# A change to a kernel

A Trainium2 kernel in raw Bass for eight cores. Each change is traced through the code before it is run; then its result is given, and at the end why.

## The reference

~~~python
import jax, jax.numpy as jnp
from jax import lax
import numpy as np
D_MODEL = 1024
BATCH = 32
SEQ = 2048
DEPTH = 1
DEC_BATCH = 8
DEC_SEQ = 2048
PAST_LEN = 128
MLA_HEADS = 8
QK_NOPE = 128
QK_ROPE = 64
QK_HEAD = QK_NOPE + QK_ROPE
V_HEAD = 128
Q_LORA = 256
KV_LORA = 256
ROPE_THETA = 10000.0
Q_BLOCK = 128
CONV_DIM = 512
CONV_WIDTH = 31
D_FF = 4 * D_MODEL
EPS = 1e-6
IN_COLS = Q_LORA + KV_LORA + QK_ROPE + 2 * CONV_DIM + 2 * D_MODEL
SPLITS = [Q_LORA, Q_LORA + KV_LORA, Q_LORA + KV_LORA + QK_ROPE, Q_LORA + KV_LORA + QK_ROPE + 2 * CONV_DIM]
kernel_name = "gated_mla_conformer_encoder"
def rms_norm(x, g):
    xf = x.astype(jnp.float32)
    y = xf * lax.rsqrt(jnp.mean(xf * xf, axis=-1, keepdims=True) + EPS)
    return (y * g.astype(jnp.float32)).astype(x.dtype)
def layer_norm(x, g, b):
    xf = x.astype(jnp.float32)
    mu = jnp.mean(xf, axis=-1, keepdims=True)
    xc = xf - mu
    var = jnp.mean(xc * xc, axis=-1, keepdims=True)
    y = xc * lax.rsqrt(var + EPS) * g.astype(jnp.float32) + b.astype(jnp.float32)
    return y.astype(x.dtype)
def rope_tables(seq_len):
    inv_freq = 1.0 / (ROPE_THETA ** (jnp.arange(0, QK_ROPE, 2, dtype=jnp.float32) / QK_ROPE))
    pos = jnp.arange(seq_len, dtype=jnp.float32)
    ang = pos[:, None] * inv_freq[None, :]
    ang = jnp.concatenate([ang, ang], axis=-1)
    return jnp.cos(ang), jnp.sin(ang)
def apply_rope(x, cos, sin):
    xf = x.astype(jnp.float32)
    x1, x2 = jnp.split(xf, 2, axis=-1)
    rot = jnp.concatenate([-x2, x1], axis=-1)
    return (xf * cos[None, :, None, :] + rot * sin[None, :, None, :]).astype(x.dtype)
def blocked_attention(q, k, v):
    b, s, h, dqk = q.shape
    n_blk = s // Q_BLOCK
    qb = q.reshape(b, n_blk, Q_BLOCK, h, dqk).transpose(1, 0, 2, 3, 4)
    scale = QK_HEAD ** -0.5
    def one_block(q_blk):
        sc = jnp.einsum('bqhd,bkhd->bhqk', q_blk, k, preferred_element_type=jnp.float32) * scale
        p = jax.nn.softmax(sc, axis=-1).astype(v.dtype)
        return jnp.einsum('bhqk,bkhv->bqhv', p, v)
    out = lax.map(one_block, qb)
    return out.transpose(1, 0, 2, 3, 4).reshape(b, s, h, v.shape[-1])
def encoder_layer(x, g_mix, w_in, g_q_lat, w_uq, g_kv_lat, w_ukv, g_qk_q, g_qk_k,
                  w_o_attn, w_dw, b_dw, g_conv_ln, b_conv_ln, w_o_conv, w_out,
                  g_ffn, w_ff1, w_ff2):
    b, s, _ = x.shape
    h = rms_norm(x, g_mix)
    proj = h @ w_in
    q_lat, kv_lat, k_pe, conv_in, gate_in = jnp.split(proj, SPLITS, axis=-1)
    cos, sin = rope_tables(s)
    q = (rms_norm(q_lat, g_q_lat) @ w_uq).reshape(b, s, MLA_HEADS, QK_HEAD)
    kv = (rms_norm(kv_lat, g_kv_lat) @ w_ukv).reshape(b, s, MLA_HEADS, QK_NOPE + V_HEAD)
    k_nope, v = jnp.split(kv, [QK_NOPE], axis=-1)
    k_pe_h = jnp.broadcast_to(k_pe[:, :, None, :], (b, s, MLA_HEADS, QK_ROPE))
    k = jnp.concatenate([k_nope, k_pe_h], axis=-1)
    q = rms_norm(q, g_qk_q)
    k = rms_norm(k, g_qk_k)
    q = jnp.concatenate([q[..., :QK_NOPE], apply_rope(q[..., QK_NOPE:], cos, sin)], axis=-1)
    k = jnp.concatenate([k[..., :QK_NOPE], apply_rope(k[..., QK_NOPE:], cos, sin)], axis=-1)
    attn = blocked_attention(q, k, v).reshape(b, s, MLA_HEADS * V_HEAD)
    attn_out = attn @ w_o_attn
    a, gt = jnp.split(conv_in, 2, axis=-1)
    u = a * jax.nn.sigmoid(gt)
    u = lax.conv_general_dilated(
        u, w_dw, window_strides=(1,),
        padding=[(CONV_WIDTH // 2, CONV_WIDTH // 2)],
        dimension_numbers=('NWC', 'WIO', 'NWC'),
        feature_group_count=CONV_DIM) + b_dw
    u = jax.nn.silu(layer_norm(u, g_conv_ln, b_conv_ln))
    conv_out = u @ w_o_conv
    gate_a, gate_c = jnp.split(jax.nn.sigmoid(gate_in), 2, axis=-1)
    x = x + (gate_a * attn_out + gate_c * conv_out) @ w_out
    hf = rms_norm(x, g_ffn)
    x = x + jnp.square(jax.nn.relu(hf @ w_ff1)) @ w_ff2
    return x
def setup_inputs(seed: int = 0) -> dict:
    key = jax.random.key(seed)
    ks = jax.random.split(key, 20)
    def w(k, shape, fan_in):
        return jax.random.normal(k, shape, jnp.float32) * (fan_in ** -0.5)
    def gain(k, shape):
        return 1.0 + 0.05 * jax.random.normal(k, shape, jnp.float32)
    def bias(k, shape):
        return 0.01 * jax.random.normal(k, shape, jnp.float32)
    L = DEPTH
    return {
        "x_prompt": jax.random.normal(ks[0], (BATCH, SEQ, D_MODEL), jnp.float32),
        "x_sample": jax.random.normal(ks[1], (DEC_BATCH, DEC_SEQ, D_MODEL), jnp.float32),
        "g_mix": gain(ks[2], (L, D_MODEL)),
        "w_in": w(ks[3], (L, D_MODEL, IN_COLS), D_MODEL),
        "g_q_lat": gain(ks[4], (L, Q_LORA)),
        "w_uq": w(ks[5], (L, Q_LORA, MLA_HEADS * QK_HEAD), Q_LORA),
        "g_kv_lat": gain(ks[6], (L, KV_LORA)),
        "w_ukv": w(ks[7], (L, KV_LORA, MLA_HEADS * (QK_NOPE + V_HEAD)), KV_LORA),
        "g_qk_q": gain(ks[8], (L, QK_HEAD)),
        "g_qk_k": gain(ks[9], (L, QK_HEAD)),
        "w_o_attn": w(ks[10], (L, MLA_HEADS * V_HEAD, D_MODEL), MLA_HEADS * V_HEAD),
        "w_dw": w(ks[11], (L, CONV_WIDTH, 1, CONV_DIM), CONV_WIDTH),
        "b_dw": bias(ks[12], (L, CONV_DIM)),
        "g_conv_ln": gain(ks[13], (L, CONV_DIM)),
        "b_conv_ln": bias(ks[14], (L, CONV_DIM)),
        "w_o_conv": w(ks[15], (L, CONV_DIM, D_MODEL), CONV_DIM),
        "w_out": w(ks[16], (L, D_MODEL, D_MODEL), D_MODEL),
        "g_ffn": gain(ks[17], (L, D_MODEL)),
        "w_ff1": w(ks[18], (L, D_MODEL, D_FF), D_MODEL),
        "w_ff2": w(ks[19], (L, D_FF, D_MODEL), D_FF),
    }
def reference(x_prompt, x_sample, g_mix, w_in, g_q_lat, w_uq, g_kv_lat, w_ukv, g_qk_q, g_qk_k,
              w_o_attn, w_dw, b_dw, g_conv_ln, b_conv_ln, w_o_conv, w_out, g_ffn, w_ff1, w_ff2):
    y_prompt = x_prompt
    y_sample = x_sample
    for l in range(DEPTH):
        params = (g_mix[l], w_in[l], g_q_lat[l], w_uq[l], g_kv_lat[l], w_ukv[l], g_qk_q[l], g_qk_k[l],
                  w_o_attn[l], w_dw[l], b_dw[l], g_conv_ln[l], b_conv_ln[l], w_o_conv[l], w_out[l],
                  g_ffn[l], w_ff1[l], w_ff2[l])
        y_prompt = encoder_layer(y_prompt, *params)
        y_sample = encoder_layer(y_sample, *params)
    return (y_prompt, y_sample)
~~~

## The kernel

This version passes the check below. Parts that the changes do not touch are left out, as marked.

~~~python
import numpy as np
from contextlib import ExitStack
import concourse.bass as bass
import concourse.mybir as mybir
from concourse.bass_utils import run_bass_kernel_spmd
F32 = mybir.dt.float32
BF16 = mybir.dt.bfloat16
AF = mybir.ActivationFunctionType
ALU = mybir.AluOpType
D = 1024
H = 8
QKH = 192
# ... lines 13 to 19 left out
QB = 512
# ... lines 21 to 25 left out
class Op:
    __slots__ = ("eng", "fn", "waits", "sig", "sigval", "dma_key", "dma_val")
class Sched:
# ... lines 29 to 78 left out
    def add(self, eng, fn, reads=(), writes=(), dma_key=None):
        op = Op()
        op.eng = eng
        op.fn = fn
        op.sig = False
        op.sigval = 0
        op.dma_key = dma_key
        op.dma_val = 0
        rregs = [g for g in (self.region(a) for a in reads) if g is not None]
        wregs = [g for g in (self.region(a) for a in writes) if g is not None]
        deps = {}
        for g in rregs:
            self._scan(g, False, deps, eng)
        for g in wregs:
            self._scan(g, True, deps, eng)
        waits = []
        for p, kind in deps.items():
            if p.dma_key is not None:
                waits.append(("dma", p.dma_key, 16 * self.dma_cnt[p.dma_key]))
            else:
                if p.eng == eng and eng == "pe":
                    continue
                p.sig = True
                waits.append(("eng", p))
        op.waits = waits
        for g in rregs:
            self._record(g, op, False)
        for g in wregs:
            self._record(g, op, True)
        if dma_key is not None:
            self.dma_cnt[dma_key] = self.dma_cnt.get(dma_key, 0) + 1
            op.dma_val = 16 * self.dma_cnt[dma_key]
        self.streams[eng].append(op)
        self.nops += 1
        return op
# ... lines 114 to 119 left out
    def act(self, out, in_, func, scale=1.0, bias=0.0, accum=None):
        reads = [in_]
        if not isinstance(scale, (int, float)):
            reads.append(scale)
        if not isinstance(bias, (int, float)):
            reads.append(bias)
        writes = [out] + ([accum] if accum is not None else [])
        kw = {}
        if accum is not None:
            kw["accum_out"] = accum
        self.add("act", lambda e: e.activation(out=out, in_=in_, func=func, scale=scale, bias=bias, **kw),
                 reads=reads, writes=writes)
    def rsqrt(self, out, in_, scale, eps, mhalf):
        self.ts("dve", out, in_, scale, ALU.mult, eps, ALU.add)
        self.tt("pool", out, out, mhalf, ALU.pow)
    def ts(self, eng, out, in0, s1, op0, s2=None, op1=None):
        reads = [in0]
        if not isinstance(s1, (int, float)):
            reads.append(s1)
        if s2 is not None and not isinstance(s2, (int, float)):
            reads.append(s2)
        kw = {}
        if op1 is not None:
            kw["op1"] = op1
        self.add(eng, lambda e: e.tensor_scalar(out=out, in0=in0, scalar1=s1, scalar2=s2, op0=op0, **kw),
                 reads=reads, writes=[out])
    def tt(self, eng, out, in0, in1, op):
        self.add(eng, lambda e: e.tensor_tensor(out=out, in0=in0, in1=in1, op=op),
                 reads=[in0, in1], writes=[out])
    def stt(self, out, in0, scalar, in1, op0, op1):
        reads = [in0, in1]
        if not isinstance(scalar, (int, float)):
# ... lines 152 to 157 stand in the diff
        else:
            self.add(eng, lambda e: e.tensor_copy(out=out, in_=in_), reads=[in_], writes=[out])
    def memset(self, eng, out, val):
        self.add(eng, lambda e: e.memset(out, val), writes=[out])
    def dma(self, out, in_, key, reads=(), writes=(), slow=False, eng="sp"):
        kw = {"allow_slow_non_contiguous": True} if slow else {}
        self.add(eng, lambda e: e.dma_start(out=out, in_=in_, **kw), reads=reads, writes=writes, dma_key=key)
    def final_wait(self):
        op = Op()
        op.eng = "sp"
        op.fn = None
        op.sig = False
        op.sigval = 0
        op.dma_key = None
        op.dma_val = 0
        op.waits = [("dma", k, 16 * c) for k, c in self.dma_cnt.items()]
        self.streams["sp"].append(op)
    def emit(self):
        nc = self.nc
        es = self.es
        esem = {e: es.enter_context(nc.semaphore(f"{self.tag}_e_{e}")) for e in self.ENGS if e != "sp"}
        dsem = {}
        for i, k in enumerate(self.dma_cnt):
            dsem[k] = es.enter_context(nc.semaphore(f"{self.tag}_d{i}"))
        for e, ops in self.streams.items():
            n = 0
            for op in ops:
                if op.dma_key is None and op.sig:
                    n += 1
                    op.sigval = n
        def run(ename, eng):
            waited = {}
            for op in self.streams[ename]:
# ... lines 191 to 199 left out
                if op.fn is None:
                    continue
                inst = op.fn(eng)
# ... lines 203 to 222 left out
class BufPool:
    def __init__(self, items):
        self.free = list(items)
    def get(self):
        assert self.free, "buffer pool exhausted (emission-order bug)"
        return self.free.pop(0)
    def put(self, x):
        self.free.append(x)
    def take(self, x):
        for i, f in enumerate(self.free):
            if f is x:
                return self.free.pop(i)
        raise AssertionError("requested buffer not free (emission-order bug)")
class WStream:
    def __init__(self, sch, ring, units):
        self.sch = sch
# ... lines 239 to 245 left out
    def pump(self):
        while self.freeslots and self.next_load < len(self.units):
            s = self.freeslots.pop(0)
# ... lines 249 to 256 left out
        i = self.next_get
        self.next_get += 1
        assert i in self.loaded, "weight ring too small for simultaneous units"
        s = self.loaded[i]
        return (i, self.ring[:, s, :])
    def done(self, h):
        s = self.loaded.pop(h[0])
        self.freeslots.append(s)
        self.pump()
UNITS = ([("Q1", 2048), ("A1", 2560), ("A20", 4096), ("A21", 4096), ("A3", 4096), ("UQ", 3072)]
         + [("M%d" % c, 3584) for c in range(8)] + [("O%d" % h, 4096) for h in range(2)]
         + [("F%d_%d" % (q, u), 4096) for q in range(2) for u in range(4)]
         + [("G%d_%d" % (q, u), 4096) for q in range(2) for u in range(4)])
UOFF = {}
_o = 0
for _n, _c in UNITS:
    UOFF[_n] = _o
    _o += 128 * _c
WTOT = _o
NG = 34 + 4 * CW
class Flow:
    def __init__(self):
        self.T = 0.0
        self.heap = []
        self.flags = set()
        self.tick = None
    def later(self, dt, fn):
        due = self.T + dt
        k = len(self.heap)
        while k > 0 and self.heap[k - 1][0] > due:
            k -= 1
# ... lines 288 to 294 stand in the diff
    def get(self, pool):
        while not pool.free:
            self.pop()
        return pool.get()
    def take(self, pool, x):
        while not any(f is x for f in pool.free):
            self.pop()
        return pool.take(x)
    def run(self, cost, fn):
        if fn is not None:
            fn()
        self.T += cost
        while self.heap and self.heap[0][0] <= self.T:
            self.pop()
        if self.tick is not None:
            self.tick()
    def flush(self):
        while self.heap:
            self.pop()
    def merge(self, *streams):
        tot = [max(sum(c for c, _ in st), 1e-9) for st in streams]
        cum = [0.0] * len(streams)
        pos = [0] * len(streams)
        while True:
            best = None
            for k, st in enumerate(streams):
                if pos[k] < len(st):
                    f = cum[k] / tot[k]
                    if best is None or f < best[0]:
                        best = (f, k)
# ... lines 325 to 327 left out
            c, fn = streams[k][pos[k]]
            pos[k] += 1
            cum[k] += c
            self.run(c if fn is not None else 0.0, fn)
def build_program(nseq, S):
# ... lines 333 to 342 left out
    g_qk_q = din("g_qk_q", [QKH])
    g_qk_k = din("g_qk_k", [QKH])
# ... lines 345 to 357 left out
    with ExitStack() as es:
# ... lines 359 to 373 left out
        uact = sb("uact", [128, 4, QB], BF16)
        cacc = sb("cacc", [128, 4, QB], F32)
# ... lines 376 to 378 left out
        x1buf = sb("x1buf", [128, 4, 1024], F32)
        xn = sb("xn", [128, 2, 1024], BF16)
        W16 = sb("W16", [128, 4096 + 8 * 4 * VS], BF16)
        gm = sb("gm", [128, 4, QB], F32)
        xa = sb("xa", [128, 2, 1024], F32)
        xTA = sb("xTA", [128, 8, QB], BF16)
        latn = sb("latn", [128, 4, 256], BF16)
        latq = sb("latq", [128, 4, 256], BF16)
        latT = sb("latT", [128, 2, QB], BF16)
        krd = sb("krd", [128, 4, 128], BF16)
        ust = sb("ust", [128, 4, QB], BF16)
        qlst = sb("qlst", [128, 2, QB], BF16)
        tabsQ = sb("tabsQ", [128, 4, 2, 64], F32)
        tabsK = sb("tabsK", [128, 4, 2, 64], F32)
        th = sb("th", [128, 4, 128], F32)
        junk = sb("junk", [128, 1024], BF16)
        st = sb("st", [128, 320], F32)
        cst = sb("cst", [128, NG], F32)
        mhalf = sb("mhalf", [128, 16], F32)
        ident = sb("ident", [128, 128], BF16)
        identf = sb("identf", [128, 128], F32)
        psum = E(nc.psum_tensor("psum", [128, 8, 512], F32))
        gsb = gm[:, 0:2, :]
        mtmp = gm[:, 2:4, :]
        hT = W16[:, 0:8192].rearrange("p (k n) -> p k n", n=QB)
        mT = W16[:, 0:4096].rearrange("p (k n) -> p k n", n=QB)
        Kst = W16[:, 0:4096].rearrange("p (h n) -> p h n", n=QB)
        Vst = W16[:, 4096:4096 + 8 * 4 * VS].rearrange("p (h t n) -> p h t n", h=8, n=VS)
        lnT = lnaN[:, 0:1024].rearrange("p (a n) -> p a n", a=2)
        aN = lnaN[:, 1024:2048].rearrange("p (a t n) -> p a t n", a=2, n=128)
# ... lines 409 to 415 stand in the diff
        g_ffn = cst[:, 8:16]
        g_ql = cst[:, 16:18]
        g_kvl = cst[:, 18:20]
        gqn = cst[:, 20:21]
        gkn = cst[:, 21:22]
        gln = cst[:, 22:26]
        bln = cst[:, 26:30]
        bdw = cst[:, 30:34]
        wdc = cst[:, 34:34 + 4 * CW].rearrange("p (i j) -> p i j", i=4)
        ss4 = st[:, 0:4]
        ssA4 = st[:, 8:12]
        ssQA = st[:, 16:24]
        sskpe = st[:, 24:28]
        ssk = st[:, 32:64].rearrange("p (t h) -> p t h", h=8)
        zk = st[:, 64:96].rearrange("p (t h) -> p t h", h=8)
        ssq = st[:, 96:128].rearrange("p (t h) -> p t h", h=8)
        rq = st[:, 160:192].rearrange("p (t h) -> p t h", h=8)
        lsum = st[:, 192:196]
        lssq = st[:, 196:200]
        lmean = st[:, 200:204]
        lmsq = st[:, 204:208]
        lvar = st[:, 208:212]
        rcp = st[:, 240:248].rearrange("p (a t) -> p a t", a=2)
        rs4 = st[:, 256:260]
        rsA4 = st[:, 264:268]
        rsQA = st[:, 272:280]
        lrs = st[:, 288:292]
        sch = Sched(nc, es, "m")
        pbank = [psum[:, i, :] for i in range(8)]
        pa = BufPool(pbank[0:5])
# ... lines 446 to 452 left out
        uF = ([wu("%s%d_%d" % (f, q, u)) for q in range(2) for f in "FG" for u in range(4)])
# ... lines 454 to 467 left out
        stg_out = ([uact[:, 2 * k:2 * k + 2, :].rearrange("p k n -> p (k n)") for k in range(2)]
# ... lines 469 to 507 left out
        sch.dma(out=xa[:, 0, :], in_=x_d[0, 0:128, :], key=("xa", 0), writes=[xa[:, 0, :]])
        sch.dma(out=xa[:, 1, :], in_=x_d[0, 128:256, :], key=("xa", 1), writes=[xa[:, 1, :]])
        sch.dma(out=cst[:], in_=gpk, key="cst", writes=[cst[:]])
# ... lines 511 to 527 left out
            sch.dma(out=sU[p][:, :, S + 16:S + 32].rearrange("i p n -> p i n"), in_=zv, key="uz",
                    reads=[krd[:]], writes=[dreg("U%d" % p, S + 16, S + 32)])
        sch.ts("dve", cst[:, 34:34 + 4 * CW], cst[:, 34:34 + 4 * CW], 0.5, ALU.mult)
        sch.ts("dve", cst[:, 22:30], cst[:, 22:30], 0.5, ALU.mult)
        tcs = gm[:, :, :].rearrange("p a n -> p (a n)")[:, 0:2 * NT * 64].rearrange("p (c t d) -> p c t d", c=2, d=64)
        tqk = x1buf[:, :, :].rearrange("p a n -> p (a n)")[:, 0:4 * NT * 64].rearrange("p (q t c d) -> p q t c d", q=2, c=2, d=64)
        gro = th[:, :, 0:64]
        sch.dma(out=tcs, in_=rope_d, key="tcs", writes=[gm[:]])
        for qi, gvec in enumerate((g_qk_q, g_qk_k)):
            sch.dma(out=gro[:, 2 * qi, :], in_=gvec[128:192].partition_broadcast(128), key="gro", writes=[th[:]])
            sch.dma(out=gro[:, 2 * qi + 1, 0:32], in_=gvec[160:192].partition_broadcast(128), key="gro", writes=[th[:]])
            sch.dma(out=gro[:, 2 * qi + 1, 32:64], in_=gvec[128:160].partition_broadcast(128), key="gro", writes=[th[:]])
        for qi in (1, 0):
            for cs in range(2):
                sch.tt("dve", tqk[:, qi, :, cs, :], tcs[:, cs, :, :],
                       gro[:, 2 * qi + cs:2 * qi + cs + 1, :].broadcast_to([128, NT, 64]), ALU.mult)
            sch.dma(out=sT[qi], in_=tqk[:, qi, :, :, :], key=("tqk", qi), reads=[x1buf[:]], writes=[dreg("T%d" % qi)])
        tbk = [latn[:, :, :].rearrange("p a n -> p (a n)"), latq[:, :, :].rearrange("p a n -> p (a n)")]
        M1 = 0.216
        T1 = 0.056
        fl = Flow()
        later = fl.later
        def gT(g, n):
            return g.rearrange("p (k o) -> p k o", o=1).broadcast_to([128, n, 128])
        def norm_chain(xin, ss, rs, t, dst, g, end=None):
            def a():
                sch.act(junk[:, :], xin, AF.Square, accum=ss[:, t:t + 1])
                later(1.5, b)
            def b():
                sch.rsqrt(rs[:, t:t + 1], ss[:, t:t + 1], 1.0 / D, EPS, mhalf[:, 0:1])
# ... lines 558 to 564 stand in the diff
                for k in range(8):
                    sch.tr(bTb[:, k * 128:(k + 1) * 128], xn[:, t % 2, k * 128:(k + 1) * 128], ident[:])
                fl.T += 8 * T1
                later(0.2, lambda: e(bT, bTb))
            def e(bT, bTb):
                sch.tt("dve", dst[:, :, t * 128:(t + 1) * 128], bTb.rearrange("p (k n) -> p k n", n=128), gT(g, 8), ALU.mult)
                pf.put(bT)
                if end is not None:
                    end()
            a()
        def xa_load(j, t):
            if j == 0 and t < 2:
                return
            s, b = divmod(j, NB)
            r0 = b * QB + t * 128
            sch.dma(out=xa[:, t % 2, :], in_=x_d[s, r0:r0 + 128, :], key=("xa", t % 2), writes=[xa[:, t % 2, :]])
        def norm_A(j):
            out = []
            def first():
                xa_load(j, 0)
                xa_load(j, 1)
            for t in range(4):
                def end(t=t):
                    fl.flags.add(("nt", j, t))
                    if t < 2:
                        xa_load(j, t + 2)
                    if t == 3:
                        sch.dma(out=sX[j], in_=xTA[:, :, :].rearrange("p k n -> p (k n)"), key="sx",
                                reads=[xTA[:]], writes=[dreg("X%d" % j)])
                        fl.flags.add(("nA", j))
                def go(t=t, end=end):
                    if t >= 2:
                        fl.need(("nt", j, t - 2))
# ... lines 598 to 600 left out
        def stage_A1(j):
# ... lines 602 to 606 left out
            def begin():
                fl.need(("nA", j))
# ... lines 609 to 630 left out
            def lat3(t):
                bk = z[t]
                sch.act(junk[:, 0:256], bk[:, 0:256], AF.Square, accum=ssQA[:, 2 * t:2 * t + 1])
                sch.act(junk[:, 256:512], bk[:, 256:512], AF.Square, accum=ssQA[:, 2 * t + 1:2 * t + 2])
                sch.act(junk[:, 512:576], z["bky"][:, t * 64:(t + 1) * 64], AF.Square, accum=sskpe[:, t:t + 1])
# ... lines 636 to 650 left out
            def krope():
                bky = z["bky"]
                t1 = mtmp[:, 0, 0:256].rearrange("p (t d) -> p t d", d=64)
                t2 = mtmp[:, 0, 256:512].rearrange("p (t d) -> p t d", d=64)
# ... lines 655 to 691 left out
            def lat_T(t):
                fl.need(("krope", j))
                bT = fl.get(pf)
                bTb = bT.bitcast(BF16)
                sch.tr(bTb[:, 0:128], latn[:, t, 0:128], ident[:])
                sch.tr(bTb[:, 128:256], latn[:, t, 128:256], ident[:])
                sch.tr(bTb[:, 256:384], latq[:, t, 0:128], ident[:])
                sch.tr(bTb[:, 384:512], latq[:, t, 128:256], ident[:])
                sch.tr(bTb[:, 512:640], krd[:, t, :], ident[:])
                c = slice(t * 128, (t + 1) * 128)
                def ev():
                    sch.tt("dve", latT[:, :, c], bTb[:, 0:256].rearrange("p (c n) -> p c n", n=128), gT(g_kvl, 2), ALU.mult)
                    sch.tt("dve", qlst[:, :, c], bTb[:, 256:512].rearrange("p (c n) -> p c n", n=128), gT(g_ql, 2), ALU.mult)
                    sch.copy("act", KTr[:, par, tok0 + t * 128:tok0 + (t + 1) * 128], bTb[:, 512:640])
                    pf.put(bT)
                    if t == 3:
                        sch.dma(out=sL[j], in_=qlst[:, :, :].rearrange("p c n -> p (c n)"), key="ql",
                                reads=[qlst[:]], writes=[dreg("L%d" % j)])
                        fl.flags.add(("latT", j))
                later(5 * T1 + 0.2, ev)
            for p in range(4):
                L.append((8 * M1, lambda p=p: conv_g(p)))
                if p >= 2:
                    L.append((5 * T1, lambda p=p: lat_T(2 * (p - 2))))
                L.append((8 * M1, lambda p=p: conv_a(p)))
                if p >= 2:
                    L.append((5 * T1, lambda p=p: lat_T(2 * (p - 2) + 1)))
            return L
        def stage_A2(j):
            s, b = divmod(j, NB)
            par = s % 2
            tok0 = b * QB
            z = {}
            L = []
            def begin():
                fl.need(("latT", j))
                sch.memset("pool", Vst[:, :, :, 128:VS], 1.0)
                z["kv"] = W.get()
            L.append((0.0, begin))
            def kv_k(t, hf):
                w = z["kv"][1]
                bk = fl.get(pf)
                for c in range(2):
# ... lines 735 to 745 stand in the diff
            def kv_v(t, hf):
                w = z["kv"][1]
                bk = fl.get(pf)
                for c in range(2):
                    sch.mm(bk[:, :], latT[:, c, t * 128:(t + 1) * 128],
                           w[:, c * 2048 + 1024 + hf * 512:c * 2048 + 1024 + (hf + 1) * 512], c == 0, c == 1)
                if t == 3 and hf == 1:
                    W.done(z["kv"])
                def ev():
                    sch.copy("act", Vst[:, hf * 4:(hf + 1) * 4, t, 0:128], bk.rearrange("p (h n) -> p h n", n=128))
                    pf.put(bk)
                    if t == 3 and hf == 1:
                        sch.dma(out=sV[par][:, :, b * 4 * VS:(b + 1) * 4 * VS].rearrange("h p n -> p h n"),
                                in_=Vst.rearrange("p h t n -> p h (t n)"), key="vs",
                                reads=[Vst], writes=[dreg("V%d" % par, b, b + 1)])
                        fl.flags.add(("V", j))
                later(2 * M1 + 0.2, ev)
            def kv_back(t):
                fl.need(("k", j, t))
                bT = fl.get(pf)
                bTb = bT.bitcast(BF16)
                for h in range(8):
                    sch.tr(bTb[:, h * 128:(h + 1) * 128], tbk[t % 2][:, h * 128:(h + 1) * 128], ident[:])
# ... lines 769 to 774 stand in the diff
                        sch.dma(out=sK[par][:, :, tok0:tok0 + QB].rearrange("h p n -> p h n"), in_=Kst, key="ks",
                                reads=[Kst], writes=[dreg("K%d" % par, b, b + 1)])
                        fl.flags.add(("K", j))
                later(8 * T1 + 0.2, ev)
            for t in range(4):
                L.append((2 * M1, lambda t=t: kv_k(t, 0)))
                L.append((2 * M1, lambda t=t: kv_v(t, 0)))
                L.append((2 * M1, lambda t=t: kv_k(t, 1)))
                L.append((2 * M1, lambda t=t: kv_v(t, 1)))
                if t > 0:
                    L.append((8 * T1, lambda t=t: kv_back(t - 1)))
            L.append((8 * T1, lambda: kv_back(3)))
            return L
        def load_xTc(j):
            sch.dma(out=xTc[:, :, :].rearrange("p k n -> p (k n)"), in_=sX[j], key="xtc",
                    reads=[dreg("X%d" % j)], writes=[xTc[:]])
        def load_x1(j):
            s, b = divmod(j, NB)
            for t in range(4):
                r0 = b * QB + t * 128
                sch.dma(out=x1buf[:, t, :], in_=x_d[s, r0:r0 + 128, :], key=("x1", t), writes=[x1buf[:, t, :]])
        def stage_C(j, nxtA, nxtC):
            s, b = divmod(j, NB)
            tok0 = b * QB
            L = []
            z = {}
            nA_first, nA = norm_A(nxtA) if nxtA is not None else (None, [])
            for c in range(8):
                def ga(c=c):
                    z["w"] = W.get()
                    if c == 1:
                        if j > 0:
                            fl.need(("y", j - 1))
# ... lines 808 to 818 left out
                def ao():
                    fl.need(("attn", j))
# ... lines 821 to 824 left out
                    def ev():
                        sch.stt(mtmp[:, 0, :], gsb[:, 0, :], 1.0, bk[:, :], ALU.add, ALU.mult)
# ... lines 827 to 837 left out
                def co(c=c):
                    fl.need(("uact", j))
                    w = z["w"][1]
                    bk = fl.get(pf)
                    for k in range(4):
                        sch.mm(bk[:, :], w[:, (8 + k) * 128:(9 + k) * 128], uact[:, k, :], k == 0, k == 3)
                    W.done(z["w"])
                    def ev():
                        sch.stt(mtmp[:, 1, :], gsb[:, 1, :], 1.0, bk[:, :], ALU.add, ALU.mult)
                        pf.put(bk)
                        later(0.9, ev2)
                    def ev2():
                        sch.tt("pool", mT[:, c, :], mtmp[:, 0, :], mtmp[:, 1, :], ALU.add)
                        if c == 7:
                            fl.flags.add(("mT", j))
                    later(4 * M1 + 0.2, ev)
                L += [(8 * M1, ga), (8 * M1, gc), (8 * M1, ao), (4 * M1, co)]
                if c >= 3 and nA:
                    L.append(nA.pop(0))
            L += nA
            def outp(t, hf):
                if t == 0 and hf == 0:
                    fl.need(("mT", j))
                    z["o"] = [W.get(), W.get()]
                bk = fl.get(pf)
                w = z["o"][hf][1]
                for k in range(8):
                    sch.mm(bk[:, :], mT[:, k, t * 128:(t + 1) * 128], w[:, k * 512:(k + 1) * 512], k == 0, k == 7)
                if t == 3 and hf == 1:
                    W.done(z["o"][0])
                    W.done(z["o"][1])
                def ev():
                    v = x1buf[:, t, hf * 512:(hf + 1) * 512]
                    sch.stt(v, bk[:, :], 0.5, v, ALU.mult, ALU.add)
                    pf.put(bk)
                    if hf == 1:
                        later(0.9, ev2)
                def ev2():
                    def end():
                        if t == 3:
                            fl.flags.add(("n2", j))
                    norm_chain(x1buf[:, t, :], ss4, rs4, t, xTc, g_ffn, end)
# ... lines 880 to 887 left out
            def ff1(q, u, m):
                if m == 0:
                    if q == 0 and u == 0:
                        fl.need(("n2", j))
# ... lines 892 to 900 left out
                def ev():
                    if m % 2 == 0:
                        sch.act(mtmp[:, (m // 2) % 2, :], bk[:, :], AF.Relu)
                        sch.act(hT[:, u * 4 + m, :], mtmp[:, (m // 2) % 2, :], AF.Square)
                    else:
                        sch.act(mtmp[:, (m // 2) % 2, :], bk[:, :], AF.Relu)
                        sch.tt("pool", hT[:, u * 4 + m, :], mtmp[:, (m // 2) % 2, :], mtmp[:, (m // 2) % 2, :], ALU.mult)
# ... lines 908 to 910 left out
            def ff2(q, hf, t, kk2):
                if hf == 0 and t == 0:
                    for k in range(8):
                        fl.need(("h", j, q, kk2 * 8 + k))
# ... lines 915 to 928 left out
                def ev():
                    v = x1buf[:, t, hf * 512:(hf + 1) * 512]
                    sch.tt("dve", v, bk[:, :], v, ALU.add)
                    pf.put(bk)
                    if q == 1 and hf == 1:
# ... lines 934 to 938 left out
            for q in range(2):
# ... lines 940 to 942 left out
                for hf in range(2):
                    for t in range(4):
                        for kk2 in range(2):
                            L.append((8 * M1, lambda q=q, hf=hf, t=t, kk2=kk2: ff2(q, hf, t, kk2)))
            return L
        def load_kv(s, h, slot):
            par = s % 2
            if h == 0:
                for b in range(NB):
                    fl.need(("K", s * NB + b))
                    fl.need(("V", s * NB + b))
# ... lines 954 to 956 left out
        def load_B(i):
# ... lines 958 to 960 left out
            fl.need(("latT", i))
            if b + 1 < NB:
                fl.need(("A1", i + 1))
            sch.dma(out=tabsQ[:], in_=sT[0][:, b * 4:(b + 1) * 4, :, :], key="tabq", reads=[dreg("T0")], writes=[tabsQ[:]])
            sch.dma(out=qlb[:, :, :].rearrange("p c n -> p (c n)"), in_=sL[i], key="qlb", reads=[dreg("L%d" % i)], writes=[qlb[:]])
            sch.dma(out=uwin[:], in_=sU[par][:, :, tok0:tok0 + QB + 32].rearrange("i p n -> p i n"), key="uwin",
                    reads=[("dram_U%d" % par, tok0, tok0 + QB + 32, 0, 4)], writes=[uwin[:]])
        def stage_B(i):
            s, b = divmod(i, NB)
            par = s % 2
            L = []
            tb3 = tbq.rearrange("p (h d) -> p h d", d=QKH)
            t1 = t12[:, 0:512].rearrange("p (h d) -> p h d", d=64)
            t2 = t12[:, 512:1024].rearrange("p (h d) -> p h d", d=64)
            qv = psum[:, 0:3, :].rearrange("p b n -> p (b n)")
            L.append((0.0, lambda: load_kv(s, 0, 0)))
            conv_ops = [(j, k) for j in range(CW) for k in range(4)]
            conv_pos = [0]
            def conv_emit(upto):
                while conv_pos[0] < min(upto, len(conv_ops)):
                    j, k = conv_ops[conv_pos[0]]
                    conv_pos[0] += 1
                    src = uwin[:, k, j + 1:j + 1 + QB]
                    if j == 0:
                        sch.ts("dve", cacc[:, k, :], src, wdc[:, k, 0:1], ALU.mult, bdw[:, k:k + 1], ALU.add)
                    else:
                        sch.stt(cacc[:, k, :], src, wdc[:, k, j:j + 1], cacc[:, k, :], ALU.mult, ALU.add)
            def q1(t):
                if t > 0:
                    fl.need(("q", i, t - 1))
                bq = [fl.take(pa, pbank[k]) for k in range(3)]
                for j in range(3):
                    for c in range(2):
# ... lines 994 to 1006 stand in the diff
                            sch.ts("dve", tbq[:, h * QKH:(h + 1) * QKH], qv[:, h * QKH:(h + 1) * QKH], rq[:, t, h:h + 1], ALU.mult)
                        else:
                            sch.act(tbq[:, h * QKH:(h + 1) * QKH], qv[:, h * QKH:(h + 1) * QKH], AF.Copy, scale=rq[:, t, h:h + 1])
# ... lines 1010 to 1016 stand in the diff
                        fl.need(("uact", i - 1))
                    cosb = tabsQ[:, t, 0:1, :].broadcast_to([128, 8, 64])
                    sch.tt("dve", t1, tb3[:, :, 128:192], cosb, ALU.mult)
                    sch.tt("dve", t2[:, :, 0:32], tb3[:, :, 160:192], tabsQ[:, t, 1:2, 0:32].broadcast_to([128, 8, 32]), ALU.mult)
                    sch.tt("dve", t2[:, :, 32:64], tb3[:, :, 128:160], tabsQ[:, t, 1:2, 32:64].broadcast_to([128, 8, 32]), ALU.mult)
                    sch.tt("dve", qr[:, :, :], t1, t2, ALU.add)
                    bT = fl.take(pa, pbank[3])
                    bTb = bT.bitcast(BF16)
                    for h in range(8):
# ... lines 1026 to 1032 stand in the diff
                    later(2.0, f_)
                def f_():
                    bT2 = fl.take(pa, pbank[4])
                    bT2b = bT2.bitcast(BF16)
                    qr2 = qr[:, :, :].rearrange("p h d -> p (h d)")
                    for p in range(4):
                        sch.tr(bT2b[:, p * 128:(p + 1) * 128], qr2[:, p * 128:(p + 1) * 128], ident[:])
                    fl.T += 4 * T1
                    later(0.3, lambda: g_(bT2, bT2b))
                def g_(bT2, bT2b):
                    v = bT2b[:, 0:512].rearrange("p (h n) -> p h n", n=128)
                    q4 = QTr[:, :, t * 128:(t + 1) * 128].rearrange("p (a r) n -> p a r n", r=2)
                    sch.copy("act", q4[0:64, :, 0, :], v[0:64, :, :])
                    sch.copy("act", q4[64:128, :, 1, :], v[64:128, :, :])
                    pa.put(bT2)
                    fl.flags.add(("qr", i, t))
                later(6 * M1 + 0.2, a)
            for t in range(4):
                if t > 0:
                    L.append((0.0, lambda t=t: fl.need(("qs", i, t - 1))))
                L.append((6 * M1, lambda t=t: q1(t)))
                for _ in range(4):
                    L.append((QGAP, lambda: None))
            steps = [(h, kt) for h in range(H) for kt in range(NT)]
            LA = 4
            acc = {}
            pslots = {}
            def qk(k):
                if k == 0:
                    fl.need(("qr", i, 3))
                h, kt = steps[k]
# ... lines 1064 to 1073 left out
            def pv(k):
                fl.need(("e", i, k))
# ... lines 1076 to 1078 left out
                p = pslots.pop(k)
# ... lines 1080 to 1104 left out
            def head_T(h):
                if h >= 4 and i > 0:
                    fl.need(("mT", i - 1))
                bT = fl.get(pa)
                bTb = bT.bitcast(BF16)
                for t in range(4):
                    sch.tr(bTb[:, t * 128:(t + 1) * 128], aN[:, h % 2, t, :], ident[:])
                fl.T += 4 * T1
                def ev():
                    sch.copy("act", attnT[:, (8 * i + h) % 12, :], bTb[:, 0:512])
                    pa.put(bT)
# ... lines 1116 to 1118 left out
            def ln(t):
# ... lines 1120 to 1122 left out
                def a():
                    bk = fl.get(pa)
                    for k in range(4):
                        sch.tr(bk[:, k * 128:(k + 1) * 128], cacc[:, k, c], identf[:])
                    fl.T += 8 * T1
                    later(0.2, lambda: b_(bk))
                def b_(bk):
                    sch.act(lnT[:, i2, :], bk[:, :], AF.Identity, accum=lsum[:, c1])
                    sch.act(lnT[:, i2, :], bk[:, :], AF.Square, accum=lssq[:, c1])
                    later(1.7, lambda: c_(bk))
                def c_(bk):
# ... lines 1134 to 1138 left out
                    later(1.6, lambda: d_(bk))
                def d_(bk):
                    sch.ts("dve", lnT[:, i2, :], bk[:, :], lmean[:, c1], ALU.subtract, lrs[:, c1], ALU.mult)
                    pa.put(bk)
                    later(1.2, e_)
                def e_():
                    bT = fl.get(pa)
                    bTb = bT.bitcast(BF16)
                    for k in range(4):
                        sch.tr(bTb[:, k * 128:(k + 1) * 128], lnT[:, i2, k * 128:(k + 1) * 128], ident[:])
                    fl.T += 4 * T1
                    later(0.2, lambda: f_(bT, bTb))
                def f_(bT, bTb):
                    if t > 0:
                        fl.need(("ln", i, t - 1))
                    for k in range(4):
                        sch.act(th[:, k, :], bTb[:, k * 128:(k + 1) * 128], AF.Tanh, scale=gln[:, k:k + 1], bias=bln[:, k:k + 1])
                        sch.ts("dve", cacc[:, k, c], bTb[:, k * 128:(k + 1) * 128], gln[:, k:k + 1], ALU.mult, bln[:, k:k + 1], ALU.add)
                    pa.put(bT)
                    later(1.5, g_)
                def g_():
                    sch.stt(uact[:, :, c], th[:, :, :], 1.0, cacc[:, :, c], ALU.add, ALU.mult)
                    fl.flags.add(("ln", i, t))
                    if t == 3:
                        fl.flags.add(("uact", i))
# ... lines 1164 to 1169 left out
            def step(k):
# ... lines 1171 to 1178 left out
                for t in ln_at.get(k, ()):
                    if t == 0 and i == 0:
                        prep_all()
                    if t == 0 and i > 0:
                        fl.need(("mT", i - 1))
# ... lines 1184 to 1199 left out
        fl.tick = tick
# ... lines 1201 to 1203 left out
        for c_, fn_ in l0:
            fl.run(c_, fn_)
            fl.flush()
        for j in range(NB):
            for c_, fn_ in stage_A1(j):
                fl.run(c_, fn_)
            nx = []
            if j + 1 < NBLK:
                f0, nx = norm_A(j + 1)
                fl.need(("A1", j))
                f0()
            A2 = stage_A2(j)
            for k, (c_, fn_) in enumerate(A2):
                fl.run(c_, fn_)
                if nx and k % 5 == 4:
                    fl.run(*nx.pop(0))
            for c_, fn_ in nx:
                fl.run(c_, fn_)
        sch.dma(out=wuq[:], in_=sW["UQ"], key="wuq", reads=[dreg("W_UQ", 0, 4096)], writes=[wuq[:]])
# ... lines 1223 to 1242 left out
def rope_tables(S):
# ... lines 1244 to 1246 left out
    ang = np.concatenate([ang, ang], axis=-1).astype(np.float32)
# ... lines 1248 to 1255 left out
def pack_weights(w):
# ... lines 1257 to 1260 left out
    for u in range(2):
        P["A2%d" % u] = np.concatenate([_tiles(wi, 576 + g * 512 + (u * 2 + j) * 128, 128)
                                        for j in range(2) for g in range(2)], axis=1)
# ... lines 1264 to 1266 left out
    for c in range(8):
        P["M%d" % c] = np.concatenate([_tiles(w["w_o_attn"], c * 128, 128), _tiles(w["w_o_conv"], c * 128, 128),
                                       _tiles(wi, 1600 + c * 128, 128), _tiles(wi, 2624 + c * 128, 128)], axis=1)
    for h in range(2):
        P["O%d" % h] = _tiles(w["w_out"], h * 512, 512)
    for q in range(2):
        for u in range(4):
            P["F%d_%d" % (q, u)] = _tiles(wff1, (q * 4 + u) * 512, 512)
            hf, kk2 = divmod(u, 2)
            k0 = (q * 16 + kk2 * 8) * 128
            P["G%d_%d" % (q, u)] = _tiles(wff2[k0:k0 + 1024], hf * 512, 512)
    return np.concatenate([np.ascontiguousarray(P[n], dtype=np.float32).reshape(-1) for n, _ in UNITS])
def pack_vectors(w):
    cols = [w["g_mix"].reshape(8, 128).T, w["g_ffn"].reshape(8, 128).T, w["g_q_lat"].reshape(2, 128).T,
            w["g_kv_lat"].reshape(2, 128).T, w["g_qk_q"][0:128].reshape(128, 1), w["g_qk_k"][0:128].reshape(128, 1),
            w["g_conv_ln"].reshape(4, 128).T, w["b_conv_ln"].reshape(4, 128).T, w["b_dw"].reshape(4, 128).T,
            w["w_dw"].reshape(CW, 4, 128).transpose(2, 1, 0).reshape(128, 4 * CW)]
    return np.ascontiguousarray(np.concatenate(cols, axis=1), dtype=np.float32)
# ... lines 1285 to 1287 left out
def kernel(**inputs):
# ... lines 1289 to 1292 left out
    xall = np.concatenate([xp, xs], axis=0)
# ... lines 1294 to 1310 left out
    yall = np.concatenate([r["y"] for r in res.results], axis=0)
    return (np.ascontiguousarray(yall[:nb_p]), np.ascontiguousarray(yall[nb_p:]))
~~~

## The check

Each version is built for the chip and then run in the instruction-level simulator with its race detector on. The run must end, and the outputs must be finite and agree with the reference within bounds. A version can fail by a data race, a semaphore race, a deadlock, NaN or inf, wrong values, a read of memory that it has not written, or a refusal by the build. The simulator fills memory that was never written with NaN and refuses most reads of bytes that still belong to an earlier tile.

## Change 1, to the kernel above

~~~diff
--- before.py
+++ after.py
@@ -152,6 +152,9 @@
             reads.append(scalar)
         self.add("dve", lambda e: e.scalar_tensor_tensor(out=out, in0=in0, scalar=scalar, in1=in1, op0=op0, op1=op1),
                  reads=reads, writes=[out])
+    def reduce(self, out, in_):
+        self.add("dve", lambda e: e.tensor_reduce(out=out, in_=in_, axis=mybir.AxisListType.X, op=ALU.add),
+                 reads=[in_], writes=[out])
     def copy(self, eng, out, in_):
         if eng == "act":
             self.add("act", lambda e: e.activation(out=out, in_=in_, func=AF.Copy), reads=[in_], writes=[out])
@@ -288,7 +291,9 @@
         self.heap.insert(k, (due, fn))
     def pop(self):
         assert self.heap, "nothing left to run (emission-order bug)"
-        self.heap.pop(0)[1]()
+        due, fn = self.heap.pop(0)
+        self.T = max(self.T, due)
+        fn()
     def need(self, flag):
         while flag not in self.flags:
             self.pop()
@@ -409,7 +414,7 @@
         t12 = lnaN[:, :].bitcast(F32)
         prf = pring_v[:, :, :].rearrange("p a n -> p (a n)")
         tbq = prf[:, 0:1536]
-        junkq = prf[:, 2048:2560]
+        sqq = cacc[:, :, :].rearrange("p a n -> p (a n)")[:, 0:1536]
         Kr = [kvr[:, p, 0:S] for p in range(2)]
         Vr = [kvr[:, p, S:S + NT * VS].rearrange("p (t n) -> p t n", n=VS) for p in range(2)]
         g_mix = cst[:, 0:8]
@@ -558,7 +563,7 @@
                 later(1.3, c)
             def c():
                 sch.ts("dve", xn[:, t % 2, :], xin, rs[:, t:t + 1], ALU.mult)
-                later(1.3, d)
+                later(2.8, d)
             def d():
                 bT = fl.get(pf)
                 bTb = bT.bitcast(BF16)
@@ -735,11 +740,10 @@
                     sch.mm(bk[:, :], latT[:, c, t * 128:(t + 1) * 128],
                            w[:, c * 2048 + hf * 512:c * 2048 + (hf + 1) * 512], c == 0, c == 1)
                 def ev():
-                    for h in range(4):
-                        sch.act(junk[:, h * 128:(h + 1) * 128], bk[:, h * 128:(h + 1) * 128], AF.Square,
-                                accum=ssk[:, t, hf * 4 + h:hf * 4 + h + 1])
+                    sch.act(mtmp[:, hf, :], bk[:, :], AF.Square)
                     sch.copy("dve", tbk[t % 2][:, hf * 512:(hf + 1) * 512], bk[:, :])
                     pf.put(bk)
+                    later(0.8, lambda: sch.reduce(ssk[:, t, hf * 4:hf * 4 + 4], mtmp[:, hf, :].rearrange("p (h d) -> p h d", d=128)))
                     if hf == 1:
                         fl.flags.add(("k", j, t))
                 later(2 * M1 + 0.2, ev)
@@ -769,6 +773,8 @@
                 def ev():
                     sch.ts("dve", Kst[:, :, t * 128:(t + 1) * 128], bTb.rearrange("p (h n) -> p h n", n=128), gkn, ALU.mult)
                     pf.put(bT)
+                    later(1.2, ev2)
+                def ev2():
                     sch.ts("dve", zk[:, t, :], ssk[:, t, :], sskpe[:, t:t + 1], ALU.add, QKH * EPS, ALU.add)
                     sch.tt("pool", rk[:, par, b * 4 + t, :], zk[:, t, :], mhalf[:, 0:8], ALU.pow)
                     if t == 3:
@@ -994,13 +1000,14 @@
                         sch.mm(bq[j][:, :], qlb[:, c, t * 128:(t + 1) * 128],
                                wuq[:, c * 1536 + j * 512:c * 1536 + (j + 1) * 512], c == 0, c == 1)
                 def a():
-                    for h in range(8):
-                        jo = (h % 2) * QKH
-                        sch.act(junkq[:, jo:jo + QKH], qv[:, h * QKH:(h + 1) * QKH], AF.Square, accum=ssq[:, t, h:h + 1])
-                    later(4.8, b_)
+                    if i > 0:
+                        fl.need(("uact", i - 1))
+                    sch.act(sqq, qv, AF.Square)
+                    later(1.9, b_)
                 def b_():
+                    sch.reduce(ssq[:, t, :], sqq.rearrange("p (h d) -> p h d", d=QKH))
                     sch.rsqrt(rq[:, t, :], ssq[:, t, :], 1.0 / QKH, EPS, mhalf[:, 0:8])
-                    later(2.1, c_)
+                    later(3.2, c_)
                 def c_():
                     for h in range(8):
                         if h % 2 == 0:
@@ -1010,7 +1017,7 @@
                     for x in bq:
                         pa.put(x)
                     fl.flags.add(("qs", i, t))
-                    later(1.6, d_)
+                    later(2.6, d_)
                 def d_():
                     if i > 0:
                         fl.need(("attn", i - 1))
@@ -1026,7 +1033,7 @@
                         sch.tr(bTb[:, h * 128:(h + 1) * 128], tb3[:, h, 0:128], ident[:])
                     fl.flags.add(("q", i, t))
                     fl.T += 8 * T1
-                    later(0.3, lambda: e_(bT, bTb))
+                    later(0.4, lambda: e_(bT, bTb))
                 def e_(bT, bTb):
                     sch.ts("dve", QTn[:, :, t * 128:(t + 1) * 128], bTb.rearrange("p (h n) -> p h n", n=128), gqn, ALU.mult)
                     pa.put(bT)
~~~

### Trace

1. The hunks in order.
   - Hunk 1 adds `reduce`, a DVE `tensor_reduce` (axis X, add) recorded through `add`.
   - Hunk 2 makes `Flow.pop` set `self.T = max(self.T, due)` before the call.
   - Hunk 3 drops `junkq` (in the P ring) and adds `sqq`, the first 1536 F32 columns of `cacc` (rows 0 to 2).
   - Hunk 4 moves norm step `d` from 1.3 to 2.8 after `c` (`xn`).
   - Hunk 5 changes `kv_k`: one Square into `mtmp[:, hf, :]`, and 0.8 later a reduce into four columns of `ssk`.
   - Hunk 6 changes `kv_back`: `zk`, `rk`, the `Kst` DMA and flag `K` move into `ev2`, 1.2 after `ev`.
   - Hunk 7 changes `q1`: `fl.need(("uact", i - 1))`, one Square of banks 0 to 2 into `sqq`, and a reduce into `ssq[:, t, :]`. The delays become 1.9 and 3.2.
   - Hunks 8 and 9 raise two q delays, to 2.6 and 0.4.

2. Operands of the reduces. `sqq.rearrange("p (h d) -> p h d", d=QKH)` is [128, 8, 192] F32 and the output `ssq[:, t, :]` is [128, 8] F32. The `mtmp` form is [128, 4, 128] into [128, 4]. Both are SBUF to SBUF on DVE along the free dimension, which the Trainium skill's VectorE page gives as what the engine can reduce, and nothing is low precision. The Square reads `qv`, 1536 columns over three PSUM banks. The advanced-details page states that one instruction may read several banks on trn2. The output is a 4-byte SBUF tile. All are legal.

3. Neighbours on DVE. In `b_` the reduce writes `ssq`, and the `ts` inside `rsqrt` reads it on the same engine. Is there a wait? `add` skips a dependency only under `if p.eng == eng and eng == "pe"`, so DVE after DVE gets `p.sig = True` and a wait. The skill's VectorE page warns that the pipeline drain alone does not make this safe, and the wait supplies what is needed. ACT to DVE for `sqq` and `mtmp` goes the same way.

4. Hardware ordering follows emission order, so the real hazard is a closure emitted in the wrong order. `pop` takes the smallest due time, and `T` no longer lags behind a forced pop. Does the jump break anything? `later` computes `T + dt` with `T` monotone, so a successor is always due after its predecessor by at least `dt`. The change tightens the order.

5. `mtmp[:, 0]` in A2, first trip. Let `kv_k(0,0)` be called at T=0 with M1=0.216. Its `ev` is due 0.632, `T` reaches 0.432 and then 0.864 after `kv_v(0,0)`, and `ev` runs there. The reduce is due 1.664 and runs when `T` reaches 1.728. `kv_k(1,0)` is called at 1.728 or later and its `ev` is due 2.36 or later, so the overwrite comes after the reduce.

6. `mtmp[:, 1]`: `kv_k(0,1)` is called at 0.864, its `ev` runs at 1.728, and the reduce is due 2.528. `kv_k(1,1)` is called at 2.592 or later, its `ev` due 3.224 or later. The middle and last trips add a `kv_back` (0.448) and norm items, which widen the gap. If a large jump makes `ev` late, two more 0.432 items still precede the next call for the same `hf`, 0.864 against 0.8. A bank wait in `fl.get(pf)` pops by due time and keeps that order.

7. Other users of `mtmp`. `krope` writes `mtmp[:, 0]` in A1, and `lat_T` needs `("krope", j)` while A2 begins with `fl.need(("latT", j))`, so those values are consumed first. A following A1 reaches `krope` only after its latent work, well past 0.8. Stage C writes `mtmp` in `ev` of `ao`, after two 8*M1 items. `ff1` writes and reads it inside one `ev`. No live value is crossed where the lines are printed.

8. Is `ssk` complete when `zk` reads it? Flag `("k", j, t)` is set in the `ev` of `hf == 1` at time X, before its reduce, due X+0.8. `kv_back(t)` cannot be called before X, its `ev` is due at or after X+0.648, and `ev2` at or after X+1.848. The reduce pops first and is a leaf that cannot be suspended. The reduce for `hf == 0` is earlier still. Had `zk` stayed in `ev`, the bound of 0.648 alone would not have shown the order; with `later(1.2, ev2)` it is shown.

9. Are `Kst` and `sskpe` held until the delayed `ev2`? For t=3 it is due about 1.85 after `kv_back(3)`. The next writer of `W16[:, 0:4096]` in stage C is `mT` at `co`, after 28 matmuls (6.05) plus 0.2 and 0.9. A new A1 rewrites `sskpe` column 3 only in `lat3(3)`, after four token tiles of matmuls. Flag `K` moves with the DMA, and `load_kv` needs it. Both stay intact.

10. `xn` with the longer delay. `norm_A` has `fl.need(("nt", j, t - 2))`, set in `e`, before slot t % 2 is reused. In stage C two tiles of the same parity are 4 items of 1.728, that is 6.9, apart if t is the outer loop, against 2.8. That loop order is left out. Its `W.done` of both units at `t == 3 and hf == 1` agrees with t outer. Even at 3.456 apart the nominal times keep the order, with less margin.

11. `sqq` over `cacc`, from the previous block. `ln(t)` of block i-1 last reads `cacc` in `g_`, and for t=3 that sets `("uact", i-1)`. Do all four complete first? `f_` needs `("ln", i, t-1)`, so the flag implies all four. `a()` waits for it before the Square. At i=0 there is no earlier `ln`.

12. `sqq` within a block. `a` of t=1 follows `q1(1)`, which needs `("q", i, 0)`, set in `d_` after `b_` has emitted its reduce. The same holds for t=2 and 3, so one buffer is enough.

13. `sqq` against this block's convolution. Could `conv_emit` put `cacc[:, k, :]` down before `a` of t=3 and lose it? The filler items after `q1` are `lambda: None`. The four `q1` items precede the attention steps, and `qk(0)` has `fl.need(("qr", i, 3))`, reached only through `a`, `b_`, and on to `g_` of t=3. The calls of `conv_emit` are left out; `pv(0)` needs `("e", i, 0)`, which comes from a `qk`. Convolution emitted within or after those comes after the last reduce, and its `j == 0` op overwrites rather than accumulates.

14. Can the new `need` in `a()` run the heap dry? It holds banks 0 to 2, leaving 3 and 4 of `pa` for `ln` of block i-1, which takes one bank at a time. `head_T` gives its bank back in `ev`. Trouble needs `f_` of `ln(3)` suspended beneath `a()`, which requires `ln(2)` to be less than 1.5 from done. The spacing in `ln_at` is left out. A need of the same flag already stood in `d_`, though with banks 0 to 2 released. No printed line produces the cycle.

15. Removal of `junkq`. Nothing printed still uses it, and `tbq` keeps columns 0 to 1535 of the ring. `tbq` reuse is held by `("q", i, t-1)`; `qr` reuse also rests on the delays. `f_` of t is due 2.4 after `d_`, while the next `d_` is at least 1.5+1.9+3.2+2.6 later.

16. Weighing. No certain fault was found. The riskiest new access is the Square into `sqq` over `cacc`; `fl.need(("uact", i - 1))` closes it behind and `fl.need(("qr", i, 3))` ahead. The deferred `ssk` reduce is closed by `later(1.2, ev2)` together with the advancing `T`. What remains is the unseen placement of `conv_emit` and `ln_at`. The forecast is a pass.

Verdict before the run: it passes the check (chance of passing: 84 in 100).

### Result

The version passed the check. It also gave the right result on a Trainium2 chip.

## Why change 1 passed

A near version gave wrong values:

~~~text
output 0 (32, 2048, 1024): relative error 1.062e-01 (under 2e-2 is asked for); farthest at (24, 1747, 670): -1.8789479732513428 for 5.7854204177856445
output 1 (8, 2048, 1024): relative error 1.226e-01 (under 2e-2 is asked for); farthest at (2, 1697, 454): -1.2880055904388428 for 6.647428512573242
~~~

From that version to this one:

~~~diff
--- before.py
+++ after.py
@@ -292,5 +292,7 @@
     def pop(self):
         assert self.heap, "nothing left to run (emission-order bug)"
-        self.heap.pop(0)[1]()
+        due, fn = self.heap.pop(0)
+        self.T = max(self.T, due)
+        fn()
     def need(self, flag):
         while flag not in self.flags:
~~~

The decisive place is `xn[:, t % 2, :]` in the norm chains of stage C, which no flag guards. `c` writes the slot, and `d`, now `later(2.8, d)`, transposes it. Tile 3 reuses tile 1's slot, and `ff1` forces the heap with `fl.need(("n2", j))`.

Take `outp(1,1)` at time 0, with t as the outer loop and its `ev` due 8 * M1 + 0.2 after the call (the lines that set the order and that delay are not printed). Items cost 1.728 where stage C runs with no other stream merged in. Tile 1's `c` runs at about 9.09, counting the 0.448 that `d` of tile 0 adds, so its `d` is due at about 11.89. Tile 3's `ev` runs at the same T.

With T frozen during forced pops, tile 3's `ev2`, `b` and `c` are due at 9.99, 10.59 and 10.39, all before 11.89. Tile 3 overwrites `xn[:, 1, :]` and tile 1 then transposes tile 3's rows. The semaphores follow this emission order, so values are wrong without a race.

With `self.T = max(self.T, due)` they become 9.99, 11.49 and 12.79, so `d` of tile 1 is emitted first. The rule is in the code: emission order defines the dependencies.

The message fits: rows 1747 and 1697 are 211 and 161 modulo 512, both in tile 1. With the old 1.3, the same replay has `d` of tile 1 due at 10.39, before `b` of tile 3 at 10.59, so it is emitted before tile 3's `c`.

The trace in hindsight. The forecast was right, but the trace did not close the main risk. Step 4 asked about T and saw that `pop` keeps order; step 10 reached `xn` but never ran the forced pops.

Step 10 is false in "that is 6.9, apart if t is the outer loop, against 2.8": the order that matters is tile 3's `c` at about 12.79 against tile 1's `d` at about 11.89, a margin of about 0.9. Its last sentence, "Even at 3.456 apart the nominal times keep the order", gives no safety either: with hf as the outer loop the same replay, with the advancing clock, puts tile 3's `c` at about 9.08 and tile 1's `d` at about 10.78.

Step 16 is false in "together with the advancing `T`": the `ssk` reduce is due 0.8 and `ev2` at least 1.2 after a T that never falls, so frozen T keeps that order too.

Steps 10, 13 and 14 rested on left-out lines (loop order, `conv_emit` calls, `ln_at`). The pass settles those doubts for this version.

To carry over. When a change lengthens a delay in a software-timed emission heap, replay each unguarded buffer reuse through the forced pops of `need`, with the clock as it stands there, and not only through the nominal spacing.
